# A change to a kernel

A Trainium2 kernel in Tile. Each change is traced through the code before it is run; then its result is given, and at the end why.

## The inputs

From the reference program:

~~~python
D_MODEL = 1024
BATCH = 1
SEQ = 256
DEPTH = 2
N_MIXERS = 2
HEAD_DIM = 64
N_HEADS = D_MODEL // HEAD_DIM
N_RWKV = (DEPTH + 1) // 2
N_MOBA = DEPTH // 2
DECAY_LORA = max(32, int(round(1.8 * D_MODEL ** 0.5 / 32)) * 32)
AAA_LORA = max(32, int(round(1.8 * D_MODEL ** 0.5 / 32)) * 32)
GATE_LORA = max(32, int(round(0.6 * D_MODEL ** 0.8 / 32)) * 32)
GN_EPS = HEAD_DIM * 1e-5
MOBA_BLOCK = 256
MOBA_TOPK = 3
Q_CHUNK = 128
ROPE_THETA = 10000.0
D_FF = -(-8 * D_MODEL // (3 * 256)) * 256
ALPHA = (2 * DEPTH) ** 0.25
BETA = (8 * DEPTH) ** -0.25
LN_EPS = 1e-5
kernel_name = 'rwkv7_moba_deepnorm_hybrid'
_drawn_inputs = setup_inputs
def setup_inputs(seed: int = 0) -> dict:
    key = jax.random.key(seed)
    ks = iter(jax.random.split(key, 32))
    C, H, N, F = D_MODEL, N_HEADS, HEAD_DIM, D_FF
    nrm = lambda shape, s: jax.random.normal(next(ks), shape, jnp.float32) * s
    return {
        'x': nrm((BATCH, SEQ, C), 1.0),
        'rwkv_mu': jax.random.uniform(next(ks), (N_RWKV, 6, C), jnp.float32),
        'rwkv_w_rkv': nrm((N_RWKV, 3, C, C), C ** -0.5),
        'rwkv_w0': jax.random.uniform(next(ks), (N_RWKV, C), jnp.float32, -5.0, 0.5),
        'rwkv_w1': nrm((N_RWKV, C, DECAY_LORA), C ** -0.5),
        'rwkv_w2': nrm((N_RWKV, DECAY_LORA, C), 0.5 * DECAY_LORA ** -0.5),
        'rwkv_a0': nrm((N_RWKV, C), 0.1),
        'rwkv_a1': nrm((N_RWKV, C, AAA_LORA), C ** -0.5),
        'rwkv_a2': nrm((N_RWKV, AAA_LORA, C), 0.5 * AAA_LORA ** -0.5),
        'rwkv_g1': nrm((N_RWKV, C, GATE_LORA), C ** -0.5),
        'rwkv_g2': nrm((N_RWKV, GATE_LORA, C), GATE_LORA ** -0.5),
        'rwkv_k_k': 0.85 + nrm((N_RWKV, C), 0.05),
        'rwkv_k_a': 1.0 + nrm((N_RWKV, C), 0.05),
        'rwkv_r_k': nrm((N_RWKV, H, N), 0.1),
        'rwkv_gn_g': 1.0 + nrm((N_RWKV, C), 0.05),
        'rwkv_gn_b': nrm((N_RWKV, C), 0.02),
        'rwkv_w_o': nrm((N_RWKV, C, C), BETA * C ** -0.5),
        'moba_w_qkv': nrm((N_MOBA, C, 3 * C), C ** -0.5),
        'moba_w_o': nrm((N_MOBA, C, C), BETA * C ** -0.5),
        'ffn_w_in': nrm((DEPTH, C, 2 * F), C ** -0.5),
        'ffn_w_down': nrm((DEPTH, F, C), BETA * F ** -0.5),
        'ln_mix_g': 1.0 + nrm((DEPTH, C), 0.05),
        'ln_mix_b': nrm((DEPTH, C), 0.02),
        'ln_ffn_g': 1.0 + nrm((DEPTH, C), 0.05),
        'ln_ffn_b': nrm((DEPTH, C), 0.02),
    }
def setup_inputs(seed=0):
    import zlib
    import numpy as np
    out = dict(_drawn_inputs(seed))
    spreads = {}
    factors = {'rwkv_w1': 8.0,
     'rwkv_w2': 8.0,
     'rwkv_a0': 6.288,
     'rwkv_k_k': 8.0,
     'rwkv_k_a': 5.326,
     'rwkv_gn_g': 6.049,
     'rwkv_gn_b': 8.0}
    for name, (base, spread) in spreads.items():
        noise = np.random.default_rng([zlib.crc32(name.encode()), seed]).standard_normal(out[name].shape)
        drawn = base * np.exp(spread * noise) if base else spread * noise
        out[name] = __import__('jax').numpy.asarray(drawn.astype(out[name].dtype))
    for name, factor in factors.items():
        out[name] = (out[name] * factor).astype(out[name].dtype)
    return out
~~~

## The kernel

This version passes the check below. Parts that the changes do not touch are left out, as marked.

~~~python
import math
from contextlib import ExitStack
import concourse.bass as bass
import concourse.tile as tile
from concourse import mybir
from concourse._compat import with_exitstack
F32 = mybir.dt.float32
F32R = mybir.dt.float32r
AF = mybir.ActivationFunctionType
ALU = mybir.AluOpType
AX = mybir.AxisListType
PSUM = bass.MemoryType.PSUM
D = 1024
T = 256
H = 16
HD = 64
KT = D // 128
FF = 2816
NJ = FF // 128
C = 64
NC = T // C
ALPHA = 4.0 ** 0.25
LN_EPS = 1e-5
GN_EPS = HD * 1e-5
DEC = math.exp(-0.5)
# ... lines 26 to 35 stand in the diff
MARGIN = 0.9
FILLS = (2, 2, 2, 2, 1, 1, 1, 1)
FILLI = (0, 0, 0, 0)
FREE = 8
LAG = 2
KPS = 4
W2AT = 1
SELAT = 5
SPLITR = True
LATE = 0.93
FENCE = True
GQ = -1
GW = "T"
HELD = 0
RING = True
CUTS = (tuple(slice(*x) for x in ((0, 512), (512, 1024))), tuple(slice(*x) for x in ((0, 512), (512, 1024))),
        tuple(slice(*x) for x in ((512, 1024), (0, 512))))
OFF = ('ka', 'kb1', 'xxv')
MIXR = 'dve'
MIXA = "dve"
BON = 'pool'
BONW = 'g'
ORDERED = False
PL = {'wo0': [0, 1, 2, 3, 4, 5, 6, 7, 8, 9, 10, 11], 'qkv': [0, 1, 2, 3, 4, 5, 6, 7], 'wo1': [4, 5, 6, 7], 'v': [0, 1, 2, 3, 4, 5, 6, 7], 'in1': [2, 3]}
LD = {}
MIXV = 'dve'
MIXG = 'pool'
def LEADS(specs):
    res, n = {}, {}
    for i, x in enumerate(specs):
        k = n[x[0]] = n.get(x[0], -1) + 1
        if x[0] in LD:
            a, b, c = LD[x[0]]
            if a <= k < b:
                res[i] = c
    return res
def POOLED(specs):
    res, n = set(), {}
    for i, x in enumerate(specs):
        k = n[x[0]] = n.get(x[0], -1) + 1
        if k in PL.get(x[0], ()):
            res.add(i)
    return res
MU, W0, A0, KK, KA, RK, GNG, GNB = 0, 48, 56, 64, 72, 80, 88, 96
ORDER = mybir.DependencyInfo(mybir.DependencyClass.NoSync, mybir.DependencyReason.DATA)
class Stream:
    def __init__(self, engines, wp, slot, specs, I, gates):
# ... lines 83 to 85 left out
        self.wp, self.slot, self.specs, self.I, self.gates = wp, slot, specs, I, gates
        self.nl = self.nu = 0
        self.raw, self.sp, self.freed, self.done, self.ring = {}, {}, {}, {}, []
        self.split = [Event() for _ in specs]
        self.used = [Event() for _ in range(len(specs) + 1)]
    def load(self, upto):
        while self.nl < len(self.specs) and (self.nl < upto or self.specs[self.nl][1] == "native"):
            i = self.nl
            name, kind, a, b, rows, src = self.specs[i]
            if kind == "native":
                raw = self.slot([1024], f"nat{i}")
            else:
                raw = self.wp.tile([128, 1024], F32, tag="raw", name=f"raw{i}", bufs=RAW)
# ... lines 99 to 106 left out
    def run(self):
        for i, (name, kind, a, b, rows, src) in enumerate(self.specs):
# ... lines 109 to 119 left out
            hl = []
            for t in ("hi", "lo")[:1 if kind in ("stack", "cast") else 2]:
                if kind in ("keep", "cast"):
                    x = self.slot([1024], f"{t}{i}", F32R)
                else:
                    x = self.wp.tile([128, 1024], F32R, tag=t, name=f"{t}{i}", bufs=SPL)
                hl.append(x[:rows, :a * b].rearrange("p (a b) -> p a b", a=a))
# ... lines 127 to 248 left out
class Engine:
    def __init__(self, tc, eng, name, clk):
        self.tc, self.eng, self.name, self.clk, self.last, self.held = tc, eng, name, clk, None, None
    def __getattr__(self, op):
        f = getattr(self.eng, op)
        def call(*args, **kw):
            ins = f(*args, **kw).ins
            self.clk.charge(self.name, op, args, kw)
            if op != "dma_start":
                held = self.last if self.clk.ordered else self.held
                if held is not None:
# ... lines 260 to 268 left out
class Issue:
    def __init__(self, clk):
        self.clk, self.now, self.parts, self.n = clk, 0.0, [], 0
    def add(self, rank, gen, thin=False):
        self.parts.append([rank, self.n, 0.0, gen, self.clk.floor, thin])
        self.n += 1
    def reach(self, ev, *aps):
        ev.t = max(self.now, self.clk.ready(*aps))
# ... lines 277 to 283 left out
    def when(self, y):
# ... lines 285 to 290 left out
        return self.clk.ready(*(y if isinstance(y, (tuple, list)) else (y,)))
    def run(self):
        while self.parts:
            self.now = max(self.now, self.clk.free.get("PE", 0.0))
            known = [(t, p) for t, p in ((self.when(p[2]), p) for p in self.parts) if t is not None]
            self.now = max(self.now, min(t for t, _ in known))
            ready = [(t, p) for t, p in known if t <= self.now]
            low = self.clk.low(self.now)
            t, part = min(ready, key=lambda x: (low and x[1][5], x[1][0], x[1][1]))
            part[4] = self.clk.floor = max(part[4], t)
            try:
                part[2] = next(part[3])
            except StopIteration:
                self.parts.remove(part)
def weight_specs(a):
    specs = []
    def s1(name, key, idx, kind="split", cols=128):
        specs.append((name, kind, KT, cols, 128, a[key][idx]))
    def s2(name, key, cb, kind="split"):
        for q in range(4):
            specs.append((name, kind, 2, 512, 128, a[key][cb * 4 + q]))
    def ffn(i):
        for n in range(2 * FIRST):
            specs.append((f"in{i}", "split", 4, 256, 128, a[f"w_if{i}"][n]))
        for j in range(FIRST, NJ):
            for u in range(2):
                s1(f"in{i}", f"w_in{i}", (j - FIRST) * 2 + u)
            if LAG <= j < NJ - TAIL + LAG:
                specs.append((f"down{i}", "split", 1, 1024, 128, a[f"w_dn{i}"][j - LAG]))
        for j in range(NJ - TAIL, NJ):
            specs.append((f"down{i}", "keep", 1, 1024, 128, a[f"w_dn{i}"][j]))
    for p in range(KT):
        s1("k", "w_k", p, "native" if p < 2 else "split")
        if p == W2AT:
            for n in range(2):
                specs.append(("w2", "keep", 1, 1024, 128, a["w_2"][n]))
        if p == SELAT:
            specs.append(("sel", "cast", KT, 128, 48, a["selT"]))
    for p in range(KT):
        s1("r", "w_r", p)
# ... lines 331 to 340 left out
    for n, cb in enumerate((0, 2, 4, 1, 3, 5)):
        s2("qkv", "w_qkv", cb, "keep" if n == 0 else "split")
    for q in range(4):
        for cb in range(2):
# ... lines 345 to 348 left out
def trunk(ctx, tc, a, out):
# ... lines 350 to 353 left out
    const = ctx.enter_context(tc.tile_pool(name="const", bufs=1))
    wp = ctx.enter_context(tc.tile_pool(name="wp", bufs=2))
    sm = ctx.enter_context(tc.tile_pool(name="sm", bufs=2))
    tp = ctx.enter_context(tc.tile_pool(name="tp", bufs=NSLOT))
    pp = ctx.enter_context(tc.tile_pool(name="pp", bufs=8, space=PSUM))
    l0 = ctx.enter_context(ExitStack())
    early = ctx.enter_context(ExitStack())
    ep = early.enter_context(tc.tile_pool(name="ep", bufs=8))
    uid = [0]
    def nm(s):
        uid[0] += 1
        return f"{s}{uid[0]}"
    def bank(name):
        return pp.tile([128, 512], F32, tag="ps", name=nm(name))
    def slot(shape, name, dtype=F32):
        return tp.tile([128] + shape, dtype, tag="t4", name=nm(name))
    def early_slot(shape, name, dtype=F32):
        return ep.tile([128] + shape, dtype, tag="e4", name=nm(name))
    def half_slot(name, dtype=F32):
        return sm.tile([128, 2, T], dtype, tag="w2", name=nm(name), bufs=6)
    I = Issue(clk)
    E = {}
    def ev(name):
        return E.setdefault(name, Event())
    W = Stream((sync, act, dve, pool), wp, slot, weight_specs(a), I, {"wo0": ev(GW), **({"qkv": ev(f"hs0{NJ - 1 - GQ}")} if GQ >= 0 else {})})
    for i in range(2):
        at = [n for n, x in enumerate(W.specs) if x[0] == f"in{i}"][0]
        nxt = [n for n in range(at + 2 * FIRST, len(W.specs)) if W.specs[n][1] == "split"]
        for n in range(2 * FIRST):
            W.hold[nxt[n]] = ev(f"held{i}{n}")
    def mm(ps, lhsT, rhs, start, stop, **kw):
        pe.matmul(ps, lhsT, rhs, start=start, stop=stop, **kw)
    def tr(ps, src):
        pe.transpose(ps, src, ident)
    def table(fn, after):
        t = sm.tile([128, 1], F32, tag="tbl", name=nm("tbl"))
        act.activation(t, after, fn, bias=eps_ln, scale=0.0)
# ... lines 391 to 406 left out
    w1a1 = slot([KT, 128], "w1a1")
# ... lines 408 to 414 left out
    dve.tensor_scalar(ommu, vec[:, 0:48], -1.0, 1.0, ALU.mult, ALU.add)
    omka = const.tile([128, 8], F32, name="omka")
    dve.tensor_scalar(omka, vec[:, KA:KA + 8], -1.0, 1.0, ALU.mult, ALU.add)
    selrk = const.tile([128, KT, 2], F32, name="selrk")
    def pieces(new=slot):
        return [(new([4, T], "xhi", F32R), new([4, T], "xlo", F32R)) for _ in range(2)]
    def split(hi, lo, src, done=None, eng=dve):
        yield src
        act.copy(out=hi, in_=src)
        yield hi
        eng.tensor_tensor(lo, src, hi.bitcast(F32), ALU.subtract)
        if done is not None:
# ... lines 427 to 434 left out
    def c4(x):
        return x.rearrange("p a (c t) -> p a c t", c=NC)
# ... lines 437 to 440 left out
    def mm_s1(ps, w, xs, name=None):
        n = 0
        for k in range(KT):
            if name is not None and k % 2 == 0:
                yield ev(f"{name}{k // 2}")
            xh, xl = xs[k // 4]
            for ww, xx in ((w[0], xh), (w[1], xh), (w[0], xl)):
                mm(ps, ww[:, k, :], xx[:, k % 4, :], start=(n == 0), stop=(n == 3 * KT - 1))
# ... lines 449 to 451 left out
    def mm_s2(ps, w, xs, k0, half, first, last):
        n = 0
        for kk in range(2):
            xh, xl = xs[(k0 + kk) // 4]
            k = (k0 + kk) % 4
            for ww, xx in ((w[0], xh), (w[1], xh), (w[0], xl)):
                mm(ps, xx[:, k, TOK[half]], ww[:, kk, :], start=(first and n == 0), stop=(last and n == 5))
                n += 1
    def load_gb(g_, b_):
        res = []
        for src in (g_, b_):
            t = slot([D], "gb")
            act.dma_start(t, bass.AP(tensor=src.tensor, offset=src.offset, ap=[[0, 128], [1, D]]))
            res.append(t)
        return res
    def turn(src, q, name):
        ps = bank(name)
        for k in range(4):
            tr(ps[:, k * 128:(k + 1) * 128], src[:, (q * 4 + k) * 128:(q * 4 + k + 1) * 128])
        return ps.rearrange("p (k t) -> p k t", k=4)
    def layer_norm(hps, x, gb, cuts, done):
        g, b = gb
        st = sm.tile([128, 3, 6], F32, tag="lnst", name=nm("lnst"))
        for n, sl in enumerate(cuts):
            h = hps[sl.start // 512][:, sl.start % 512:sl.start % 512 + sl.stop - sl.start]
            yield h
            dve.scalar_tensor_tensor(x[:, sl], x[:, sl], ALPHA, h, ALU.mult, ALU.add)
            dve.bn_stats(st[:, n, :], x[:, sl])
        mv = sm.tile([128, 2], F32, tag="lnmv", name=nm("lnmv"))
        dve.bn_aggr(mv, st[:, :len(cuts), :])
        rs = sm.tile([128, 1], F32, tag="lnrs", name=nm("lnrs"))
        yield mv
        act.activation(rs, mv[:, 1:2], AF.Sqrt, bias=eps_ln, scale=1.0)
        dve.scalar_tensor_tensor(x[:, :512], x[:, :512], mv[:, 0:1], g[:, :512], ALU.subtract, ALU.mult)
        yield rs
        dve.reciprocal(rs, rs)
        for cb in range(2):
            sl = slice(cb * 512, cb * 512 + 512)
            if cb == 1:
                dve.scalar_tensor_tensor(x[:, sl], x[:, sl], mv[:, 0:1], g[:, sl], ALU.subtract, ALU.mult)
            dve.scalar_tensor_tensor(x[:, sl], x[:, sl], rs, b[:, sl], ALU.mult, ALU.add)
            done(cb)
            yield 0.0
    def norm_and_turn(ev_in, hps, x, gb, xs, half, done, cuts):
        yield ev_in
        fin = count(2, lambda: I.reach(done, xs[0][1][:, :, TOK[half]], xs[1][1][:, :, TOK[half]]))
        def turned(q):
            def part():
                yield x[:, q * 512:(q + 1) * 512]
                v = turn(x, q, "tr")
                I.add(1, split(xs[q][0][:, :, TOK[half]], xs[q][1][:, :, TOK[half]], v, done=fin))
            I.add(1, part())
        yield from layer_norm(hps, x, gb, cuts, turned)
    mixed = {}
    xx = [slot([4, T], "xx") for _ in range(2)]
    def shifts():
        for u in range(4):
            q, o = u // 2, (u % 2) * 2
            yield xT[q][:, o:o + 2, :]
            pool.tensor_tensor(xx[q][:, o:o + 2, :], xT[q][:, o:o + 2, 0:T], xT[q][:, o:o + 2, 1:T + 1], ALU.subtract)
    raws = {}
    def mix(rank, name, n, new=None, first=False, eng=dve):
        xs = mixed[name] = pieces(new) if new is not None else [slot([4, T], "mix") for _ in range(2)]
        left = count(4, lambda: I.reach(ev(name), *(p for x in xs for p in (x if new is not None else (x,)))))
        def fin(u):
            I.reach(ev(f"{name}{u}"), *(x[:, (u % 2) * 2:(u % 2) * 2 + 2, :] for x in (xs[u // 2] if new is not None else xs[u // 2:u // 2 + 1])))
            left()
        def part(u):
            q, o = u // 2, (u % 2) * 2
            m = half_slot("mx") if new is not None else xs[q][:, o:o + 2, :]
            mus = [vec[:, MU + n * 8 + u * 2 + k:MU + n * 8 + u * 2 + k + 1] for k in range(2)]
            x0, x1, d = xT[q][:, o:o + 2, 0:T], xT[q][:, o:o + 2, 1:T + 1], xx[q][:, o:o + 2, :]
            yield x1
            if first:
                for k in range(2):
                    i = n * 8 + u * 2 + k
                    act.activation(m[:, k, :], x1[:, k, :], AF.Copy, scale=ommu[:, i:i + 1])
                yield m
                for k in range(2):
                    dve.scalar_tensor_tensor(m[:, k, :], x0[:, k, :], mus[k], m[:, k, :], ALU.mult, ALU.add)
            else:
                yield ev("xx")
                if eng is dve:
                    yield I.idle("DVE")
                if eng is pool:
                    i = MU + n * 8 + u * 2
                    pool.tensor_tensor(m, d, vec[:, i:i + 2, None].to_broadcast([128, 2, T]), ALU.mult)
                    pool.tensor_tensor(m, m, x1, ALU.add)
                else:
                    for k in range(2):
                        dve.scalar_tensor_tensor(m[:, k, :], d[:, k, :], mus[k], x1[:, k, :], ALU.mult, ALU.add)
# ... lines 543 to 545 left out
            if new is not None:
# ... lines 547 to 561 left out
        ps = bank("lora")[:, :T]
# ... lines 563 to 594 left out
        hi, lo = (x[:, 0, :] for x in lora2[n])
# ... lines 596 to 619 left out
    AR = [slot([2, NC, 2, C], "AR") for _ in range(4)]
# ... lines 621 to 632 left out
        for hf in range(2):
# ... lines 634 to 647 left out
        ps = bank("rnT")
        pool.tensor_tensor(rnT, scanm[:48], scanm[:48], ALU.subtract)
        yield ev("w22")
        for hf in range(2):
            tr(ps[:16, TOK[hf]], rn[:, hf * 16:hf * 16 + 16])
        yield ps[:16, :T]
        act.copy(out=rnT[:16], in_=ps[:16, :T])
# ... lines 655 to 657 left out
    def weigh(u):
# ... lines 659 to 663 left out
        for j in range(2):
            p = u * 2 + j
            on("ka").tensor_scalar(w[:, j, :], av[g][:, o + j, :], vec[:, KA + p:KA + p + 1], omka[:, p:p + 1],
                              ALU.mult, ALU.add)
        for j, x in enumerate(ksrc[u]):
            js = slice(0, 2) if len(ksrc[u]) == 1 else j
            dve.tensor_tensor(kg[g][:, o:o + 2, :][:, js], x, w[:, js], ALU.mult)
# ... lines 671 to 673 left out
        for hp in range(2):
            r = HALF[hp]
            on(f"kb{hp}").tensor_tensor(KB[u][r, :, :, hp, :], c4(kg[g][r, o:o + 2, :]), c4(Gi[g][r, o:o + 2, :]), ALU.mult)
        yield I.idle("DVE")
        on("av").tensor_tensor(av[g][:, o:o + 2, :], av[g][:, o:o + 2, :], Gi[g][:, o:o + 2, :], ALU.mult)
        I.reach(ev(f"kd{u}"), KB[u], av[g][:, o:o + 2, :])
    SC = SCh = None
    BKt = [slot([2, 2, NC, C], "BKt") for _ in range(4)]
    KB = [slot([2, NC, 2, C], "KB") for _ in range(4)]
    sb = const.tile([128, 2, 16], F32, name="sb")
    rk = {}
    def keys(q):
        g, o = q // 2, (q % 2) * 2
        yield ev("rn")
        rb = bank("rb")
        for j in range(2):
            mm(rb[:, j * T:(j + 1) * T], lora2[2][0][:, q * 2 + j, :], rnT, True, True)
        kk = kkr[g][:, o:o + 2, :]
        yield rb
        dve.tensor_tensor(kk, kk, a2(rb), ALU.mult)
        yield ev(f"G{g}")
        for j in range(2):
            dve.scalar_tensor_tensor(AR[q][:, j, :, 0, :], kkr[g][:, o + j, :].rearrange("p (c t) -> p c t", c=NC),
                                     -1.0, G[g][:, o + j, :, 0:C], ALU.mult, ALU.mult)
        yield ev(f"kd{q}")
        for hp in range(2):
            r = HALF[hp]
            on(f"kk{hp}").tensor_tensor(KB[q][r, :, :, 1 - hp, :], c4(kkr[g][r, o:o + 2, :]), c4(av[g][r, o:o + 2, :]), ALU.mult)
        I.reach(ev(f"kb{q}"), KB[q], AR[q][:, :, :, 0, :])
    def receptance(q, ps):
# ... lines 704 to 707 left out
        dve.tensor_tensor(AR[q][:, :, :, 1, :], c4(r), G[g][:, o:o + 2, :, 1:C + 1], ALU.mult)
        I.reach(ev(f"ar{q}"), AR[q][:, :, :, 1, :])
# ... lines 710 to 712 left out
        dve.tensor_tensor(rk[q], r, kg[g][:, o:o + 2, :], ALU.mult)
        I.reach(ev(f"rk{q}"), rk[q])
    def scores(q):
        yield ev(f"kb{q}")
        yield ev(f"ar{q}")
        yield ev("SC")
        fin = count(4, lambda: I.reach(ev(f"sc{q}"), SC[:, :, q * 2:q * 2 + 2]))
        def done(j, hp, ps):
            dve.tensor_tensor(SC[:, hp, q * 2 + j], ps.rearrange("p (c t) -> p c t", c=NC),
                              mask[:, None, :].to_broadcast([128, NC, 128]), ALU.mult)
            fin()
        for j in range(2):
            for hp in range(2):
                rs = HALF[hp]
                ps = bank("sc")
                for c in range(NC):
                    mm(ps[:, c * 128:(c + 1) * 128], KB[q][rs, j, c].rearrange("p o t -> p (o t)"),
                       AR[q][rs, j, c].rearrange("p o t -> p (o t)"), True, True)
                I.after(ps, done, j, hp, ps)
                yield 0.0
    def transposed(q):
# ... lines 734 to 745 stand in the diff
            yield ev(f"rk{q}")
            for hf in range(2):
                for j in range(2):
                    p = q * 2 + j
                    mm(ps[:, hf * 16 + p * 2:hf * 16 + p * 2 + 2], rk[q][:, j, TOK[hf]], selrk[:, p, :], True, True)
        yield ps[:, :32]
        act.copy(out=sb, in_=ps[:, :32].rearrange("p (a h) -> p a h", a=2))
# ... lines 753 to 756 left out
    def inverse():
        LT, TT, TN = slot([32, 32], "LT"), slot([32, 32], "TT"), slot([32, 32], "TN")
        tmp = sm.tile([128, 256], F32, tag="tmp", name="tmp", bufs=1)
# ... lines 760 to 762 left out
        for q in range(1, 4):
            yield ev(f"sc{q}")
# ... lines 765 to 771 left out
        for j in range(31):
            n, m = j + 1, 31 - j
            c = 0 if n <= 8 or not SPLITR else 8 if n <= 16 else 16
            for step in range(2):
                for r0, r1 in ((0, c), (c, n)) if c else ((0, n),):
                    t3 = tmp[:, r0 * m:r1 * m].rearrange("p (a b) -> p a b", a=r1 - r0)
                    if step == 0:
                        dve.tensor_tensor(t3, LT[:, j:j + 1, j + 1:].to_broadcast([128, r1 - r0, m]),
                                          TT[:, r0:r1, j:j + 1].to_broadcast([128, r1 - r0, m]), ALU.mult)
# ... lines 781 to 783 left out
        nps, tps = [bank("n1") for _ in range(2)], [bank("t21") for _ in range(2)]
        for hp in range(2):
            I.add(4, merge(hp, TN, nps, tps), True)
        for hp in range(2):
# ... lines 788 to 798 left out
    ready = count(4, lambda: I.reach(ev("T"), SC))
    def merge(hp, TN, nps, tps):
        r = 64 * (1 - hp)
        lo, hi = slice(r, r + 32), slice(r + 32, r + 64)
        parts = [(q, slice(q * 16, q * 16 + 16)) for q in range(2)]
        yield ev(f"TN{hp}")
        for q, hs in parts:
            for i in range(16):
                mm(nps[q][hi, i * 32:(i + 1) * 32], blk(hp, 0, 1)[:, q * 16 + i, :], TN[lo, q * 16 + i, :], True, True)
            I.after(nps[q][hi], lambda q, hs: act.copy(out=TN[hi, hs, :], in_=nps[q][hi].rearrange("p (h s) -> p h s", h=16)), q, hs)
        yield from fill(FILLI[hp])
        yield ev(f"back1{hp}")
        def done(q, hs):
            act.copy(out=blk(hp, 0, 1)[:, hs, :], in_=tps[q][lo].rearrange("p (h s) -> p h s", h=16))
            ready()
        for q, hs in parts:
            yield TN[hi, hs, :]
            for i in range(16):
                mm(tps[q][lo, i * 32:(i + 1) * 32], TN[hi, q * 16 + i, :], blk(hp, 1, 1)[:, q * 16 + i, :], True, True)
            I.after(tps[q][lo], done, q, hs)
        yield from fill(FILLI[2 + hp])
    vt = [slot([D], "v") for _ in range(2)]
    UV = [slot([2, KT, HD], "UV") for _ in range(NC)]
    yt = [slot([H, HD], "y") for _ in range(2)]
    filled = [0]
    def fill(n=1):
        for _ in range(n):
# ... lines 826 to 831 left out
    def recurrence():
        S, zs, sp, fins = [None, None], [None, None], [None, None], {}
        group = [(f, i, f * 4 + i, slice(i * 64, (i + 1) * 64)) for f in range(2) for i in range(4)]
        def each(f):
            for i in range(4):
                for hp in range(2):
                    yield i, f * 4 + i, slice(i * 64, (i + 1) * 64), hp, HALF[hp], HALF[1 - hp]
        def z_done(f, z):
            zs[f] = sm.tile([128, 4, HD], F32, tag="zs", name=nm("zs"))
            act.copy(out=zs[f], in_=z[:, :256].rearrange("p (h d) -> p h d", h=4))
# ... lines 842 to 853 stand in the diff
            for hp, cp in ((0, dve.tensor_copy), (1, act.copy)):
                ur = HALF[1 - hp]
                cp(out=UV[c][ur, hp, f * 4:f * 4 + 4, :], in_=u[ur, :256].rearrange("p (h d) -> p h d", h=4))
            I.reach(ev(f"u{f}"), UV[c][:, :, f * 4:f * 4 + 4, :])
        def step_u(f, c):
            yield ev(f"zs{f}")
            u = bank("u")
            for i, p, ds, hp, vr, ur in each(f):
                mm(u[ur, ds], SC[ur, hp, p, c, 0:64], zs[f][ur, i, :], True, True)
            E[f"u{f}"] = Event()
            I.after(u[:, :256], u_done, f, c, u)
        def s_done(f, c, s):
# ... lines 866 to 878 stand in the diff
            for i, p, ds, hp, vr, ur in each(f):
                mm(s[vr, ds], BKt[p // 2][:, p % 2, hp, c, :], UV[c][:, hp, p, :], True, True)
            E[f"S{f}"] = Event()
            I.after(s[:, :256], s_done, f, c, s)
        def y_done(f, c, y):
            y3 = yt[c // 2].rearrange("p (h a) d -> p a h d", a=2)
            for hp in range(2):
                act.copy(out=y3[HALF[c % 2], hp, f * 4:f * 4 + 4], in_=y[HALF[hp], :256].rearrange("p (h d) -> p h d", h=4))
            fins[f, c // 2]()
        def step_y(f, c, Sc):
# ... lines 889 to 891 left out
            y = bank("y")
            for i, p, ds, hp, vr, ur in each(f):
                if c > 0:
                    mm(y[vr, ds], AR[p // 2][vr, p % 2, c, 1, :], Sc[vr, i, :], start=True, stop=False)
                mm(y[vr, ds], SC[:, hp, p, c, 64:128], UV[c][:, hp, p, :], start=(c == 0), stop=True)
            I.after(y[:, :256], y_done, f, c, y, rank=1)
        yield ev("T")
        for hp in range(2):
            yield ev(f"back0{hp}")
        old = [None, None]
        for c in range(NC):
            for f in range(2):
                g, e = 1 - f, c - 1 + f
                if c > 0:
                    yield ev(f"S{f}")
                old_f = S[f]
# ... lines 908 to 910 left out
                if 0 <= e < NC - 1:
# ... lines 912 to 917 left out
        yield from step_y(1, NC - 1, old[1])
    gT, Q = [slot([4, T], "gT") for _ in range(2)], [slot([4, T], "Q") for _ in range(2)]
    def bonus():
        yield ev("sb")
        yield ev(BONW)
        for hf in range(2):
# ... lines 924 to 926 left out
            for f in range(2):
                hs = slice(f * 8, f * 8 + 8)
# ... lines 929 to 931 left out
                beng.tensor_tensor(v3[:, hs], v3[:, hs], sb[:, hf, hs, None].to_broadcast([128, 8, HD]), ALU.mult)
            yield ev("g")
            for q in range(2):
# ... lines 935 to 938 left out
                for k in range(4):
                    i = GNB + q * 4 + k
                    dve.scalar_tensor_tensor(Q[q][:, k, TOK[hf]], v[:, k, :], vec[:, i:i + 1], gT[q][:, k, TOK[hf]],
                                             ALU.add, ALU.mult)
                yield Q[q][:, :, TOK[hf]]
                gs, i = gT[q][:, :, TOK[hf]], GNG + q * 4
                pool.tensor_tensor(gs, gs, vec[:, i:i + 4, None].to_broadcast([128, 4, 128]), ALU.mult)
                I.reach(ev(f"Q{hf}{q}"), Q[q][:, :, TOK[hf]], gs)
# ... lines 947 to 953 left out
        for h0 in range(0, 8, 4):
# ... lines 955 to 992 left out
    def v_part(ps, w, hf, q, kks=(0, 1)):
# ... lines 994 to 999 left out
        act.copy(out=vt[hf][:, cb * 512:(cb + 1) * 512], in_=ps)
# ... lines 1001 to 1012 left out
        act.copy(out=hgs[:rows, n * 2, :], in_=x)
# ... lines 1014 to 1020 left out
        act.copy(out=gT[u // 2][:, (u % 2) * 2:(u % 2) * 2 + 2, :], in_=a2(ps))
        if u == 3:
            I.reach(ev("g"), *gT)
    def dense0():
# ... lines 1025 to 1058 left out
        scp = l0.enter_context(tc.tile_pool(name="scp", bufs=1))
        SC = scp.tile([128, 2, KT, NC, 128], F32, name="SC")
        SCh = SC.rearrange("p a h c t -> p a (h c) t")
        I.reach(ev("SC"))
        yield ev("xv")
        mix(3, "xg", 5, eng=dict(pool=pool, dve=dve)[MIXG])
        ps = [bank("v") for _ in range(2)]
# ... lines 1066 to 1070 left out
        for hf in range(2):
            I.after(ps[hf], v_done, hf, 0, ps[hf])
        yield ev("xg")
        for n, rows in enumerate((128, 96)):
            w = yield from W.get("g1")
            ps = bank("g1")
            for k in range(KT):
                mm(ps[:rows, :T], w[:, k, :], mixed["xg"][k // 4][:, k % 4, :], start=(k == 0), stop=(k == KT - 1))
# ... lines 1079 to 1084 left out
        for u in range(4):
            ps = bank("g")
            for j in range(2):
                p = u * 2 + j
                for n, (ww, xx_) in enumerate(((g2[0][0], hgs[:, 0, :]), (g2[0][1], hgs[:, 0, :]), (g2[0][0], hgs[:, 1, :]),
                                               (g2[1][0], hgs[:96, 2, :]))):
                    mm(ps[:, j * T:(j + 1) * T], ww[:, 0, p * 128:(p + 1) * 128], xx_, start=(n == 0), stop=(n == 3))
                yield 0.0
            I.after(ps, g_done, u, ps)
        ws = []
        for _ in range(4):
            ws.append((yield from W.get("v")))
        n = 0
        for hf in range(2):
            ps = bank("v")
            for q in range(4):
                for kk in range(2):
# ... lines 1102 to 1104 left out
                    v_part(ps, ws[q], hf, q, (kk,))
# ... lines 1106 to 1110 left out
        xtok = [slot([D], "xtok") for _ in range(2)]
        for hf in range(2):
            act.dma_start(xtok[hf], a["x"][0, TOK[hf], :])
        gb = load_gb(a["ln_mix_g"][0], a["ln_mix_b"][0])
        xn = pieces()
        res = [[None] * 2 for _ in range(2)]
        kept = []
        for hf in range(2):
            res[hf] = [bank("o") for _ in range(2)]
# ... lines 1120 to 1122 left out
            for cb, q in todo:
                yield ev(f"xy{hf}{q // 2}")
                if (hf, cb) == (1, 1):
                    w = kept[q]
                else:
                    w = yield from W.get("wo0")
                    if cb == 1:
                        kept.append(w)
                mm_s2(res[hf][cb], w, xs0, q * 2, hf, q == 0, q == 3)
                yield 0.0
            I.add(1, norm_and_turn(ev(f"h0{hf}"), res[hf], xtok[hf], gb, xn, hf, ev(f"x1{hf}"), CUTS[1] if hf == 0 else CUTS[2]))
            I.reach(ev(f"h0{hf}"), *res[hf])
        return xn, xtok
    def ffn(i, xs, evs, finish):
        hs, acc = {}, [[None] * 2 for _ in range(2)]
        fp = pools["fp"]
        def hidden(j, ps):
            yield ps
            sg = fp.tile([128, T], F32, tag="silu", name=nm("silu"))
            act.activation(sg, ps[:, 0:T], AF.Silu)
            yield sg
            dve.tensor_tensor(sg, sg, ps[:, T:2 * T], ALU.mult)
            hh, hl = (fp.tile([128, T], F32R, tag=t, name=nm(t), bufs=max(TAIL, LAG + 1) + 1) for t in ("hh", "hl"))
            yield from split(hh, hl, sg)
            hs[j] = (hh, hl)
            I.reach(ev(f"hs{i}{j}"), hl)
            if j == NJ - 1:
                act.fence()
                dve.fence()
                table(AF.Sqrt, hh.bitcast(F32)[:, 0:1])
        def down(j, w, hf, cuts=(slice(0, 512), slice(512, 1024))):
            hh, hl = hs[j]
            n = 0
            for ww, xx in ((w[0], hh), (w[1], hh), (w[0], hl)):
                for sl in cuts:
                    c0 = sl.start % 512
                    mm(acc[hf][sl.start // 512][:, c0:c0 + sl.stop - sl.start], xx[:, TOK[hf]], ww[:, 0, sl],
                       start=(j == 0 and n == 0), stop=(j == NJ - 1 and n == 2))
                n += 1
        first = [slot([FIRST, T], "hf", F32R) for _ in range(2)]
        for j in range(FIRST):
            hs[j] = [x[:, j, :] for x in first]
        def hidden_half(hf, ps):
            v = ps.rearrange("p (j u c) -> p u j c", u=2, c=128)
            yield ps
            sg = sm.tile([128, FIRST, 128], F32, tag="w2", name=nm("sg"), bufs=6)
            act.activation(sg, v[:, 0], AF.Silu)
            yield sg
            dve.tensor_tensor(sg, sg, v[:, 1], ALU.mult)
            yield sg
            t = bank("ht")[:, :FIRST * 128]
            for j in range(FIRST):
                tr(t[:, j * 128:(j + 1) * 128], sg[:, j, :])
            hh, hl = (x[:, :, TOK[hf]] for x in first)
            yield from split(hh, hl, t.rearrange("p (j t) -> p j t", j=FIRST))
            if hf == 1:
                for j in range(FIRST):
                    I.reach(ev(f"hs{i}{j}"), hl)
        ws = []
        for hf in range(2):
            ps = bank("gn")[:, :FIRST * 256]
            for n in range(2 * FIRST):
                if hf == 0:
                    ws.append((yield from W.get(f"in{i}")))
# ... lines 1187 to 1190 left out
                for k in range(4):
                    xh, xl = xs[q]
                    for ww, xx in ((ws[n][0], xh), (ws[n][1], xh), (ws[n][0], xl)):
                        mm(ps[:, j * 256:(j + 1) * 256], xx[:, k, TOK[hf]], ww[:, k, :],
# ... lines 1195 to 1198 left out
                yield 0.0
            I.add(1, hidden_half(hf, ps))
        for j in range(FIRST, NJ):
            ps = bank("gu")
            for u in range(2):
                w = yield from W.get(f"in{i}")
                yield from mm_s1(ps[:, u * T:(u + 1) * T], w, xs)
            I.add(1, hidden(j, ps))
            if j == FIRST:
                for hf in range(2):
                    for cb in range(2):
                        acc[hf][cb] = bank("acc")
            if LAG <= j < NJ - TAIL + LAG:
                w = yield from W.get(f"down{i}")
                yield ev(f"hs{i}{j - LAG}")
                for hf in range(2):
                    down(j - LAG, w, hf)
        ws = []
        for _ in range(TAIL):
            ws.append((yield from W.get(f"down{i}")))
        for hf in range(2):
            for sl in CUTS[0]:
                for n in range(TAIL):
                    yield ev(f"hs{i}{NJ - TAIL + n}")
                    down(NJ - TAIL + n, ws[n], hf, (sl,))
            finish(hf, acc[hf])
    att = {}
    def rope(ps, dst, hf, done):
        fp = pools["fp"]
        yield ps
        v = ps.rearrange("p (h d) -> p h d", h=8)
        m = fp.tile([128, 2, 8, HD], F32, tag="ro", name=nm("ro"))
        dve.tensor_tensor(m[:, 0], v, att["cos"][:, hf, None, :].to_broadcast([128, 8, HD]), ALU.mult)
        for s in range(2):
            dve.tensor_tensor(m[:, 1, :, s * 32:(s + 1) * 32], v[:, :, (1 - s) * 32:(2 - s) * 32],
                              att["sin"][:, hf, None, s * 32:(s + 1) * 32].to_broadcast([128, 8, 32]), ALU.mult)
# ... lines 1235 to 1239 left out
        act.copy(out=dst[:, :, TOK[hf]], in_=t)
        I.reach(done, dst[:, :, TOK[hf]])
    def head(h):
        fp = pools["fp"]
        p, hp = h // 2, h % 2
        g, o, rs = p // 4, p % 4, HALF[hp]
# ... lines 1246 to 1250 left out
        ps = bank("att")
        qT, kT = att["q"][g], att["k"][g]
        mm(ps[:, 0:128], qT[rs, o, 0:128], kT[rs, o, 0:128], True, True)
        mm(ps[:, 128:384], qT[rs, o, 128:256], kT[rs, o, :], True, True)
        yield ps[:, :384]
        s = fp.tile([128, 384], F32, tag="sc", name=nm("sc"), bufs=4)
        dve.scalar_tensor_tensor(s, ps[:, :384], SCALE, att["causal"], ALU.mult, ALU.add)
        mx = sm.tile([128, 2], F32, tag="nmx", name=nm("nmx"), bufs=4)
        sums = sm.tile([128, 2], F32, tag="sums", name=nm("sums"), bufs=4)
        parts = ((0, slice(0, 128)), (1, slice(128, 384)))
        for i, sl in parts:
            dve.tensor_reduce(mx[:, i:i + 1], s[:, sl], AX.X, ALU.max, negate=True)
        yield mx
        for i, sl in parts:
            act.activation(s[:, sl], s[:, sl], AF.Exp, bias=mx[:, i:i + 1], scale=1.0, accum_out=sums[:, i:i + 1])
# ... lines 1266 to 1269 left out
        for i, sl in parts:
            dve.tensor_scalar(s[:, sl], s[:, sl], sums[:, i:i + 1], None, ALU.mult)
        yield s
        tp_ = bank("ptr")
# ... lines 1274 to 1276 left out
        pt = fp.tile([128, 384], F32, tag="pt", name=nm("pt"), bufs=4)
        act.copy(out=pt, in_=tp_[:, :384])
        yield pt
        if hp == 0:
            att[p] = bank("pv")
# ... lines 1282 to 1284 left out
        mm(po[rs, 0:256], va[0][:, h * 64:(h + 1) * 64], pt[:, 0:256], start=True, stop=False, skip_group_check=True)
        mm(po[rs, 128:256], va[1][:, h * 64:(h + 1) * 64], pt[:, 256:384], start=False, stop=True,
# ... lines 1287 to 1293 left out
    def dense1(xs, xtok):
        fp = pools["fp"]
        cs1 = fp.tile([128, 640], F32, tag="cs1", name="cs1", bufs=1)
# ... lines 1297 to 1300 left out
        gb = load_gb(a["ln_mix_g"][1], a["ln_mix_b"][1])
        att["q"], att["k"] = [slot([4, T], "qT") for _ in range(2)], [slot([4, T], "kT") for _ in range(2)]
        va = att["v"] = [slot([D], "va") for _ in range(2)]
# ... lines 1304 to 1306 left out
        def va_done(cb, ps, hf):
            act.copy(out=va[hf][:, cb * 512:(cb + 1) * 512], in_=ps)
# ... lines 1309 to 1316 left out
        for n, cb in enumerate((0, 2, 4, 1, 3, 5)):
            ps = [bank("qkv") for _ in range(2)]
            if n == 0:
                ws = []
                for _ in range(4):
                    ws.append((yield from W.get("qkv")))
                for hf in range(2):
                    yield ev(f"x2{hf}")
                    for q in range(4):
                        mm_s2(ps[hf], ws[q], xs, q * 2, hf, q == 0, q == 3)
# ... lines 1327 to 1337 left out
        res = [[bank("o") for _ in range(2)] for _ in range(2)]
        ws = {}
        def out_part(hf, q, cb):
            mm_s2(res[hf][cb], ws[q, cb], ats, q * 2, hf, q == 0, q == 3)
        for q in range(4):
            for p in (2 * q, 2 * q + 1):
                yield ev(f"ats{p}")
            for cb in range(2):
                ws[q, cb] = yield from W.get("wo1")
                for hf in range(2 if q < HELD else 1):
                    out_part(hf, q, cb)
                    yield 0.0
        xn = pieces()
        for hf in range(2):
            I.add(1, norm_and_turn(ev(f"h1{hf}"), res[hf], xtok[hf], gb, xn, hf, ev(f"x3{hf}"), CUTS[1]))
            if hf == 1:
                for cb in range(2):
                    for q in range(HELD, 4):
                        out_part(hf, q, cb)
                        yield 0.0
            I.reach(ev(f"h1{hf}"), *res[hf])
        return xn
    pools = {}
    def dense():
        xs, xtok = yield from dense0()
        clk.ordered = False
        l0.close()
        pools["fp"] = ctx.enter_context(tc.tile_pool(name="fp", bufs=2))
        gb = load_gb(a["ln_ffn_g"][0], a["ln_ffn_b"][0])
        xn = pieces()
        def finish0(hf, ps):
            I.add(1, norm_and_turn(ev(f"f0{hf}"), ps, xtok[hf], gb, xn, hf, ev(f"x2{hf}"), CUTS[0]))
            I.reach(ev(f"f0{hf}"), *ps)
        yield from ffn(0, xs, [ev("x10"), ev("x11")], finish0)
        xs = yield from dense1(xn, xtok)
        gb1 = load_gb(a["ln_ffn_g"][1], a["ln_ffn_b"][1])
        def last(hf, ps):
            def store(cb):
                for n in range(2):
                    sl = slice(cb * 512 + n * 256, cb * 512 + n * 256 + 256)
                    (sync, act)[n].dma_start(out[0, TOK[hf], sl], xtok[hf][:, sl])
            yield from layer_norm(ps, xtok[hf], gb1, CUTS[0], store)
        yield from ffn(1, xs, [ev("x30"), ev("x31")], lambda hf, ps: I.add(1, last(hf, ps)))
    def start():
        mix(0, "xk", 2, early_slot, True)
        yield from shifts()
        I.reach(ev("xx"), *xx)
        mix(2, "xr", 0, early_slot, eng=dict(pool=pool, dve=dve)[MIXR])
        yield ev("xr")
        for p in range(KT):
            pool.tensor_scalar(selrk[:, p, :], sel2, vec[:, RK + p:RK + p + 1], None, ALU.mult)
# ... lines 1389 to 1405 left out
    for hf in range(2):
# ... lines 1407 to 1413 left out
def _constants():
# ... lines 1415 to 1421 left out
    scan = np.broadcast_to((np.arange(T) % C != 0).astype(f), (128, T))
# ... lines 1423 to 1478 left out
~~~

## The check

Each version is built for the chip and then run in the instruction-level simulator with its race detector on. The run must end, and the outputs must be finite and agree with the reference within bounds. A version can fail by a data race, a semaphore race, a deadlock, NaN or inf, wrong values, a read of memory that it has not written, or a refusal by the build. The simulator fills memory that was never written with NaN and refuses most reads of bytes that still belong to an earlier tile. Tile gives a tile its slot at its first write; tiles of one tag take their slots in the order in which the code first writes them, while other ready work may be reordered; a deadlock over slots is found when the kernel is built. The race detector takes semaphore waits and drains, with what follows from them, as order. Queue order serves between TensorE's matmuls and transposes, except in the row-tile case below; on another engine it does not order a compute instruction's write after an earlier compute instruction's read, whatever the distance. It also counts as data races, when nothing orders them, two engines on one PSUM bank and 32-partition quadrant, reads included; two matmuls from different row tiles of one tiling mode into one bank and quadrant; and two Pool instructions in which different Q7 cores both read or both write the same 16 partitions, the cores being counted from each operand's start partition. A wait on an engine's compute instruction covers its earlier compute instructions. Most reads of SBUF or PSUM bytes last written under another tensor's name are refused, padding included.

## Change 1, to the kernel above

~~~diff
--- before.py
+++ after.py
@@ -26,10 +26,10 @@
 SCALE = HD ** -0.5
 HALF = (slice(0, 64), slice(64, 128))
 TOK = (slice(0, 128), slice(128, 256))
-NSLOT = 25
+NSLOT = 24
 RAW, SPL = 3, 4
 FIRST = 2
-TAIL = 4
+TAIL = 5
 AHEAD = 0.2
 INFLIGHT = 3
 TICK, WARM = 10.24 / 3, 3060
@@ -734,12 +734,25 @@
         yield ev(f"sc{q}")
         def done(j, ps):
             act.copy(out=BKt[q][:, j].rearrange("p a c t -> p c a t"), in_=ps.rearrange("p (c a t) -> p c a t", c=NC, a=2))
+        I.add(6, stacked(q))
         for j in range(2):
             ps = bank("bkt")
             for c in range(NC):
                 tr(ps[:, c * 128:(c + 1) * 128], KB[q][:, j, c].rearrange("p o t -> p (o t)"))
             I.after(ps, done, j, ps)
             yield 0.0
+    AZ = {}
+    def stacked(q):
+        yield ev(f"sc{q}")
+        yield BKt[q]
+        AZ[q] = slot([2, 2, NC, C], "AZ")
+        for hp in range(2):
+            vr, ur = HALF[hp], HALF[1 - hp]
+            act.copy(out=AZ[q][vr, :, hp, 1:], in_=SC[vr, hp, q * 2:q * 2 + 2, 1:, 0:64])
+            yield AZ[q][vr, :, hp, 1:]
+            pool.tensor_copy(out=AZ[q][ur, :, hp, 1:], in_=AR[q][vr, :, 1:, 0, :])
+            yield AZ[q][ur, :, hp, 1:]
+        I.reach(ev(f"AZ{q}"), AZ[q][:, :, :, 1:])
     def bonus_sums():
         ps = bank("bonus")
         for q in range(4):
@@ -842,12 +855,14 @@
             I.reach(ev(f"zs{f}"), zs[f])
         def step_z(f, c):
             if c > 0:
-                yield S[f]
+                yield ev(f"AZ{2 * f + 1}")
+                yield UV[c][:, :, f * 4:f * 4 + 4, :]
             z = bank("z")
             for i, p, ds, hp, vr, ur in each(f):
-                mm(z[ur, ds], SC[vr, hp, p, c, 0:64], UV[c][vr, hp, p, :], start=True, stop=(c == 0))
-                if c > 0:
-                    mm(z[ur, ds], AR[p // 2][vr, p % 2, c, 0, :], S[f][vr, i, :], start=False, stop=True)
+                if c == 0:
+                    mm(z[ur, ds], SC[vr, hp, p, c, 0:64], UV[c][vr, hp, p, :], True, True)
+                else:
+                    mm(z[ur, ds], AZ[p // 2][:, p % 2, hp, c, :], UV[c][:, hp, p, :], True, True)
             E[f"zs{f}"] = Event()
             I.after(z[:, :256], z_done, f, z)
         def u_done(f, c, u):
@@ -866,13 +881,15 @@
             Sn = sm.tile([128, 4, HD], F32, tag=f"S{f}", name=nm("S"))
             sv = s[:, :256].rearrange("p (a d) -> p a d", a=4)
             gc = GC[:, f * 4:f * 4 + 4, c:c + 1].to_broadcast([128, 4, HD])
-            if c == 0:
-                dve.tensor_tensor(Sn, sv, gc, ALU.mult)
-            else:
+            if c > 0:
                 dve.tensor_tensor(Sn, sv, S[f], ALU.add)
-                dve.tensor_tensor(Sn, Sn, gc, ALU.mult)
+                sv = Sn
+            for hp in range(2):
+                vr, ur = HALF[hp], HALF[1 - hp]
+                dve.tensor_tensor(UV[c + 1][ur, hp, f * 4:f * 4 + 4, :], sv[vr], gc[vr], ALU.mult)
+            (dve if c == 0 else pool).tensor_tensor(Sn, sv, gc, ALU.mult)
             S[f] = Sn
-            I.reach(ev(f"S{f}"), Sn)
+            I.reach(ev(f"S{f}"), UV[c + 1][:, :, f * 4:f * 4 + 4, :])
         def step_s(f, c):
             yield ev(f"u{f}")
             s = bank("s")
~~~

### Trace

1. Hunks in diff order.
   - Constants: `NSLOT` goes 25 to 24 (tag `t4`, 4160 bytes each); `TAIL` goes 4 to 5 (kept `down` weights, `hh`/`hl` bufs).
   - `transposed`: adds part `stacked(q)` at rank 6. It writes four `AZ[q]`, shape [2, 2, NC, C], tag `t4`, from `SC` (ACT) and `AR` (Pool).
   - `step_z`: new waits; for c > 0 one 128-row matmul per head from `AZ` and `UV[c]`.
   - `s_done`: writes the scaled state into the `UV[c + 1][ur]` rows. `Sn` is scaled on DVE for c = 0 and on Pool otherwise. Event `S{f}` now covers `UV[c + 1]`.

2. Space. One slot less is -4160 bytes per partition. `bufs=max(TAIL, LAG + 1) + 1` goes 5 to 6 for two tags of [128, 256] fp32, which is +2048 bytes. The net is -2112 bytes. `AZ[q]` holds 2·2·4·64 = 1024 words, which fit one slot. The space question closes.

3. `TAIL` in the loops. NJ = 22. The spec test `LAG <= j < NJ - TAIL + LAG` is now j = 2..18, which gives `down` weights 0..16; the keep loop gives 17..21. In `ffn` the same test yields `down(0)` to `down(16)`, and the tail takes 5 weights with `NJ - TAIL + n` = 17..21. The start flag stays at j = 0 and the stop flag at j = 21. Does `hh` with 6 buffers suffice? `hs[17..21]` are held, which is five. `hs[16]` makes a sixth and is read at j = 18. The write of `hs[21]` waits only for `hs[15]`, which is read at j = 17. No cycle arises.

4. Meaning of the stack. `KB[u][r, :, :, hp, :]` holds k and `KB[q][r, :, :, 1 - hp, :]` holds kk·a, so in `SC` the rows `vr` with columns 0:64 are the k-by-a block, and rows `ur` are the block that `inverse` replaces (`r = 64 * (1 - hp)` in `merge`). The old z was `SC[vr]ᵀ UV[vr] + AR[vr]ᵀ S[vr]`. Now `AZ` rows `vr` are `SC[vr, hp, ..., 1:, 0:64]` and rows `ur` are `AR[q][vr, :, 1:, 0, :]`. `UV[c]` rows `vr` are v and rows `ur` are the state. The sum over 128 rows is the same. The shown merge writes do not alter the `vr` rows that were copied.

5. Shapes and indices. For hp = 0: ACT output [64, 2, 3, 64] from `SC[0:64, 0, 2q:2q+2, 1:, 0:64]`, same shape. Pool output `AZ[64:128, :, 0, 1:]` from `AR[0:64, :, 1:, 0, :]`, [64, 2, 3, 64]. Head pair p reads `AZ[p // 2][:, p % 2, hp, c, :]` for c = 1, 2, 3. Chunk 0 of `AZ` is never written; is it read? `if c == 0:` takes the `SC` path, and the event names only `1:`. No unwritten read follows.

6. Pool legality. `AR`, `AZ`, `Sn` and `GC` are SBUF. At c = 0 `sv` is a PSUM view, and `(dve if c == 0 else pool)` picks DVE. At c > 0 `sv = Sn`, so Pool reads SBUF only. The Trainium skill (GPSIMD Engine Reference) bars Pool from PSUM, and the bar is respected. The DVE write to `UV[c + 1]` has both inputs at `vr`; at c > 0 both SBUF inputs start in one quadrant, so the hang clause in the Trainium skill (VectorE: DVE Perf Modes) is not met.

7. Q7 cores. The Pool copy for hp = 1 reads `AR[64:128]` with cores 0-3 and writes `AZ[0:64]` with cores 0-3. Does a 128-partition Pool instruction touch the same partitions? The printed writers of `AR` are DVE, and the readers of `AR` and `AZ` are TensorE apart from this copy. The two Pool copies of one q touch disjoint halves. `Sn` and `gc` are both used over 128 partitions by Pool, in place with the same cores. An earlier `t4` tenant used by Pool must be released before `AZ`; that release belongs to Tile.

8. Recurrence by hand, f = 0.
   - c = 0: z from `SC`; `u_done` writes `UV[0][ur]`; `step_s` reads `UV[0]`; `s_done` writes `UV[1][ur, hp, 0:4]` from PSUM times gc, then `Sn` on DVE.
   - c = 1: z reads `UV[1]` with the state; `zs` is copied; u is computed and `u_done` overwrites `UV[1][ur]`. The overwrite depends on u, u on `zs`, and `zs` on z, so the read precedes it.
   - s at c = 1 reads u. `dve.tensor_tensor(Sn, sv, S[f], ALU.add)` forms the unscaled sum. DVE writes `UV[2]`, then Pool scales `Sn` in place after DVE's read, a cross-engine dependency Tile tracks.
   - Last: `if 0 <= e < NC - 1` lets s run for e = 0..2, so `c + 1` is at most 3. `UV[4]` is never indexed.

   The two halves of hp are both written before `I.reach`, matching the slice `step_z` yields.

9. `step_y` reads `Sc[vr, i, :]`. `Sn` is traced inside `s_done` before the event is reached, so it exists under that name and Tile makes TensorE wait for Pool. This closes.

10. Event `AZ{2 * f + 1}`: for f = 0 head pairs 0..3 need `AZ[0]` and `AZ[1]`, but only `AZ1` is waited on. Could `AZ[0]` be unwritten? `stacked(0)` and `stacked(1)` have equal rank and the choice is `(x[1][0], x[1][1])`, lower number first. They are emitted through `transposed`, which waits on its own `sc{q}`. The first `step_z` with c > 0 also follows `ev("T")`, which needs the whole 31-step inverse and the merges. An inversion is remote.

11. PSUM. z at c > 0 writes `z[ur]` with full row tiles, start and stop both true, at disjoint columns of a quadrant. Each output is complete in one matmul, so one `start` clearing another's bits loses nothing. At c = 0 the row tiles differ for hp 0 and 1, but their outputs lie in different partition halves, as before.

12. Slots in the recurrence. `AR` 4, `BKt` 4, `AZ` 4, `UV` 4, `yt` 2, `gT` 2, `Q` 2, `vt` 2 give 24, equal to `NSLOT`. Before `T`, `LT`, `TT` and `TN` add 3 while `yt` is not yet written, if all three are held at once. `xtok`, `gb` and the output pieces come later and need `vt`, `UV[0]` and `UV[1]` released. `vt` ends with the bonus, and `UV[0]`, `UV[1]` end with y at c = 1; neither needs those later tiles. The waits just ahead of `xtok` (lines 1106 to 1110) are left out, so a cycle is not shown.

13. Slots around the FFN. During the last hidden columns: xs 4, `xtok` 2, `gb` 2, kept `down` 10, together 18, plus `first` 2 if still held. Six remain, while the `qkv` group may keep 8. A cycle would need an order that keeps `hidden(21)` behind the seventh `qkv` copy. The stream's throttle is in lines left out. At `finish0` the tail matmuls need only `ws` and `hs`, so they release kept slots without `xn`.

14. Weighing. Algebra, bounds, names, engines and PSUM all close. The riskiest new access is the state write into `UV[c + 1][ur]`, later overwritten by `u_done`; the chain z, `zs`, u closes it. The remaining risk is a build-time slot deadlock from four more long-lived tiles with one slot fewer, and no printed line completes such a cycle. A pass is the forecast.

Verdict before the run: it passes the check (chance of passing: 70 in 100).

### Result

The version deadlocked.

~~~text
DeadlockException: Deadlock detected!
Tile hi29_1387 (needed by I-1389, InstTensorCopy from kernel.py::255) is waiting for a slot of tag 'hi' of pool 'wp' (bufs=4); all of that tag's slots are held by hi25_1236, hi26_1311, hi27_1338, hi28_1361.
Tile raw32_1400 (needed by I-1401, InstDMACopy from kernel.py::255) is waiting for a slot of tag 'raw' of pool 'wp' (bufs=3); all of that tag's slots are held by raw29_1323, raw30_1351, raw31_1375.
Tile TN60_165 (needed by I-1410, InstStreamTranspose from kernel.py::255) is waiting for a slot of tag 't4' of pool 'tp' (bufs=24); all of that tag's slots are held by AR19_119, AR20_120, AR21_121, AR22_122, AZ159_1119, AZ160_1121, AZ161_1123, AZ162_1129, BKt23_125, BKt24_126, BKt25_127, BKt26_128, TT59_164, UV33_136, UV34_137, UV35_138, UV36_139, hg47_150, v31_134, v32_135, xhi122_868, xhi124_870, xlo123_869, xlo125_871.
If the tiles on a line above must be live at the same time, raise bufs= for their tag or give some of them another tag.
  line 1492, in kernel: with tile.TileContext(nc) as tc:
~~~

## Trying a fix

`TN60` wants a 25th `t4` slot. The printed holders are `AR` 4, `AZ` 4, `BKt` 4, `UV` 4, `v` 2, `xhi`/`xlo` 4, `hg47` and `TT59`: 24. Without the four `AZ` tiles they would be 20. The `hi` and `raw` lines are likely consequences: their weights wait for matmuls behind the merge that needs `TN60`. `AZ[q] = slot(...)` set this off; `NSLOT = 24` removed the spare. Step 12 missed the four pieces and `hg47`. `AZ` lives until chunk 3, so the repair must supply stack room without new slots. After scores, `AR[..., 0, :]` is dead and holds two chunks of stacks. `step_s` never reads chunk 3 of `BKt`, which holds the third. Both tiles already outlive z. Step 10's single event must also cover both pairs.

~~~diff
--- before.py
+++ after.py
@@ -734,5 +734,6 @@
         yield ev(f"sc{q}")
         def done(j, ps):
-            act.copy(out=BKt[q][:, j].rearrange("p a c t -> p c a t"), in_=ps.rearrange("p (c a t) -> p c a t", c=NC, a=2))
+            act.copy(out=BKt[q][:, j].rearrange("p a c t -> p c a t")[:, 0:NC - 1],
+                     in_=ps.rearrange("p (c a t) -> p c a t", c=NC, a=2)[:, 0:NC - 1])
         I.add(6, stacked(q))
         for j in range(2):
@@ -742,16 +743,19 @@
             I.after(ps, done, j, ps)
             yield 0.0
-    AZ = {}
+    def az(q, hp, c):
+        if c == NC - 1:
+            return BKt[q][:, :, hp, c, :]
+        return AR[q][:, :, c if hp else 3 * (c - 1), 0, :]
     def stacked(q):
         yield ev(f"sc{q}")
         yield BKt[q]
-        AZ[q] = slot([2, 2, NC, C], "AZ")
-        for hp in range(2):
-            vr, ur = HALF[hp], HALF[1 - hp]
-            act.copy(out=AZ[q][vr, :, hp, 1:], in_=SC[vr, hp, q * 2:q * 2 + 2, 1:, 0:64])
-            yield AZ[q][vr, :, hp, 1:]
-            pool.tensor_copy(out=AZ[q][ur, :, hp, 1:], in_=AR[q][vr, :, 1:, 0, :])
-            yield AZ[q][ur, :, hp, 1:]
-        I.reach(ev(f"AZ{q}"), AZ[q][:, :, :, 1:])
+        for c in (3, 1, 2):
+            for hp in range(2):
+                vr, ur = HALF[hp], HALF[1 - hp]
+                z = az(q, hp, c)
+                act.copy(out=z[ur], in_=AR[q][vr, :, c, 0, :])
+                act.copy(out=z[vr], in_=SC[vr, hp, q * 2:q * 2 + 2, c, 0:64])
+                yield z
+        I.reach(ev(f"AZ{q}"), AR[q][:, :, :, 0, :], BKt[q][:, :, :, NC - 1, :])
     def bonus_sums():
         ps = bank("bonus")
@@ -856,5 +860,6 @@
         def step_z(f, c):
             if c > 0:
-                yield ev(f"AZ{2 * f + 1}")
+                for q in (2 * f, 2 * f + 1):
+                    yield ev(f"AZ{q}")
                 yield UV[c][:, :, f * 4:f * 4 + 4, :]
             z = bank("z")
@@ -863,5 +868,5 @@
                     mm(z[ur, ds], SC[vr, hp, p, c, 0:64], UV[c][vr, hp, p, :], True, True)
                 else:
-                    mm(z[ur, ds], AZ[p // 2][:, p % 2, hp, c, :], UV[c][:, hp, p, :], True, True)
+                    mm(z[ur, ds], az(p // 2, hp, c)[:, p % 2, :], UV[c][:, hp, p, :], True, True)
             E[f"zs{f}"] = Event()
             I.after(z[:, :256], z_done, f, z)
~~~

The printed peak falls from 24 plus `TN60` to 21 of 24. Moving chunk 3 to `BKt` first, then chunk 1 to columns 0 and 1, then chunk 2 to columns 3 and 2, reads every `AR` block before it is overwritten. Tile orders those reads and writes. Risks are a left-out reader of `AR[..., 0, :]` and a later slot shortage: `NSLOT` is still one below the passing kernel while `TAIL` keeps two more weight slots. Chance of passing: 70 in 100.

The patched version passed the check.

The run confirms that the build finds an order with `AZ` stored in `AR` and `BKt`, `NSLOT = 24` and `TAIL = 5`; it was not run on a chip. It tests no hunk alone. "Both tiles already outlive z" is false for `BKt`: its last reader, `step_s` at chunk 2, precedes z at chunk 3. "After scores, `AR[..., 0, :]` is dead" left out the stack copies themselves: a block is dead only once they have read it, which is why the order of the chunks matters. That the repair "must supply stack room without new slots" was too strict: a 25th slot was not tried. That no left-out line reads the reused parts was a guess. The Pool copies moved to ACT.

## Why change 1 failed

The slot rule decides. A tag's slots go by first write, and a tile keeps its slot until its last use. `stacked(q)` waited only for `ev(f"sc{q}")` and `BKt[q]`, so its first write could precede that of `TN`. The only printed reads of `AZ` are in `step_z` for c > 0, and `recurrence` begins with `yield ev("T")`. That event comes from the `ready` calls in `merge`, which reads `TN`. The `AZ` slots could therefore not be released until `TN` had one.

Before the change `BKt` was already held across the inverse in this way, since it is first written in `transposed` and the printed code reads it only in `step_s`, after `T`. There was room for it: with the other printed holders `TN` would have been the 21st tile of 25. With the four `AZ` tiles it would have been the 25th of 25, so on that count `NSLOT = 24` took the slot that it needed. The printed `TAIL` edit concerns weights and `hh`/`hl` buffers of the FFN, which come later, so it does not bear on this stall.

On a chip. The build stops while the instructions are being ordered, so no program exists and nothing reaches a chip.

The trace in hindsight. Step 12 went wrong. It counted 24 with `yt`, then wrote "`LT`, `TT` and `TN` add 3 while `yt` is not yet written". By its own list that is 22 + 3 = 25 against 24, but the sum was not made. It also counted `gT`, `Q` and `LT`, which are not among the holders in the message.

The order was visible. Step 10 itself noted that `step_z` follows `ev("T")`, so an `AZ` tile taken at `sc{q}` is idle yet unreleasable throughout the inverse. Step 14's "no printed line completes such a cycle" is therefore false: `AZ[q] = slot(...)`, `yield ev("T")` and the `TN` reads in `merge` close one once the tag is full. Step 13 looked for the deadlock in the FFN, a later place than the one that failed.

The patched version avoids the question, because the stacks take no slot of their own.

To carry over. When a change adds long-lived tiles to a shared tag, check whether their first write can precede a tile of that tag which must be written before their last reader can run. Add up the holders at that moment. If no slot is left for that tile, give the tag more slots, first write the new tiles later, or place the data in parts of live tiles that nothing reads any more.
